# A change to a kernel

A Trainium2 kernel in raw Bass. Each change is traced through the code before it is run; then its result is given, and at the end why.

## The inputs

From the reference program:

~~~python
D_MODEL = 1024
BATCH = 1
SEQ = 512
DEPTH = 2
MEM_LEN = 256
GRID_W = 64
CHUNK = 128
Q_BLOCK = 128
EPS = 1e-6
GM_GROUPS = 4
GM_GROUP_DIM = 128
GM_WIDTH = GM_GROUPS * GM_GROUP_DIM
HEAD_DIM = 64
N_Q_HEADS = 8
N_KV_HEADS = 2
Q_PER_KV = N_Q_HEADS // N_KV_HEADS
ATT_WIDTH = N_Q_HEADS * HEAD_DIM
KV_WIDTH = N_KV_HEADS * HEAD_DIM
ROPE_THETA = 10000.0
MIX_WIDTH = GM_WIDTH + ATT_WIDTH
IN_WIDTH = 2 * GM_WIDTH + ATT_WIDTH + 2 * KV_WIDTH
SPLITS = (GM_WIDTH, 2 * GM_WIDTH, 2 * GM_WIDTH + ATT_WIDTH, 2 * GM_WIDTH + ATT_WIDTH + KV_WIDTH)
X_HEADS = 4
X_HEAD_DIM = D_MODEL // X_HEADS
N_EXPERTS = 16
EC_FACTOR = 2
EXPERT_FF = 1024
PLE_DIM = 256
N_EVEN = (DEPTH + 1) // 2
N_ODD = DEPTH // 2
RWKV_HEADS = 8
RWKV_HEAD_DIM = 64
RWKV_WIDTH = RWKV_HEADS * RWKV_HEAD_DIM
DECAY_RANK = 64
ICLR_RANK = 64
GATE_RANK = 128
RWKV_SHIFT_COLS = 3 * RWKV_WIDTH + DECAY_RANK + ICLR_RANK
RWKV_COLS = RWKV_SHIFT_COLS + GATE_RANK
RWKV_GN_EPS = 64e-5
HYENA_COLS = 3 * HYENA_WIDTH
def setup_inputs(seed=0):
    out = dict(first_inputs(seed))
    for name, value in second_inputs(seed + 1).items():
        if name != "x":
            out[name + "_2"] = value
    return out
def setup_inputs(seed=0):
    import zlib
    import numpy as np
    out = dict(_drawn_inputs(seed))
    spreads = {}
    factors = {'xattn_norm_g': 4.101,
     'mem_norm_g': 3.825,
     'rwkv_w_up_2': 2.758,
     'rwkv_a0_2': 6.008,
     'rwkv_ln_w_2': 8.0,
     'rwkv_ln_b_2': 8.0,
     'hy_f_freq_2': 2.73,
     'na_norm_2': 8.0,
     'na_q_g_2': 8.0,
     'na_k_g_2': 8.0,
     'na_rpb_2': 8.0,
     'ffn_norm_2': 4.071,
     'ffn_conv_b_2': 4.104,
     'ple_norm_2': 150.154}
    for name, (base, spread) in spreads.items():
        noise = np.random.default_rng([zlib.crc32(name.encode()), seed]).standard_normal(out[name].shape)
        drawn = base * np.exp(spread * noise) if base else spread * noise
        out[name] = jnp.asarray(drawn.astype(out[name].dtype))
    for name, factor in factors.items():
        out[name] = (out[name] * factor).astype(out[name].dtype)
    return out
~~~

## The kernel

This version passes the check below. Parts that the changes do not touch are left out, as marked.

~~~python
import math
from contextlib import ExitStack, contextmanager
import numpy as np
import concourse.bass as bass
from concourse import mybir
F32 = mybir.dt.float32
F32R = mybir.dt.float32r
U32 = mybir.dt.uint32
ALU = mybir.AluOpType
ACT = mybir.ActivationFunctionType
AX_X = mybir.AxisListType.X
P = 128
T = 512
D = 1024
KT = D // P
TT = T // P
BANK = 512
EPS = 1e-6
GRID_W = 64
MEM = 256
HEAD = 64
# ... lines 22 to 36 left out
        self.landed = [ctx.enter_context(nc.semaphore(f"weights_landed{i}")) for i in range(slots + lent)]
# ... lines 38 to 40 left out
        self.tiles = [tile[:, i, :] for i in range(slots)] + [None] * lent
# ... lines 42 to 48 left out
    def lend(self, tiles, until, at=0):
# ... lines 50 to 52 left out
        src, n = self.pieces[0]
        to, src = (a.rearrange("p (k n) -> p k n", n=n)[:, :, cols] for a in (self.tiles[0][:, 0:src.shape[1]], src))
# ... lines 55 to 83 left out
        src, cols = self.pieces[i]
# ... lines 85 to 88 left out
    made = 0
    def sbuf(self, ctx, name, shape, dtype=F32):
        self.made += 1
        return ctx.enter_context(self.nc.sbuf_tensor(f"{name}_{self.made}", shape, dtype))
# ... lines 93 to 102 left out
    def link(ins):
        count[0] += 1
        ins.then_inc(sem, 1)
        eng.wait_ge(sem, count[0])
        return ins
# ... lines 108 to 112 left out
    for _, h, _, n in piece_shapes(rows, cols, tall, wide):
# ... lines 114 to 123 left out
    def __init__(self, src, rows, outs_of, evac, engine, n_tok=T, gain=None, norm=None, made_by=None, wait_made=None,
                 lag=0, after=None, tall=KT, made_at=None, view=None):
        self.view = view or ((lambda a: a), (lambda a: a))
        self.staggered = False
        self.src, self.rows, self.outs_of, self.evac, self.engine = src, rows, outs_of, evac, engine
        self.n_tok, self.gain, self.norm, self.made_by, self.wait_made = n_tok, gain, norm, made_by, wait_made
        self.lag, self.after, self.tall, self.made_at = lag, after or {}, tall, made_at
        self.outs = [o for outs in outs_of for o in outs]
        self.bank, self.ordinal, self.whole, self.unit = ({} for _ in range(4))
class Norm:
    def __init__(self, src, tiles, inv_n, n_tok=T, by_token=False, gain=None, square_at=0, spread_at=0, root_at=None,
                 made_by=None, wait_made=None, keep=None, weight=None, eps=0):
        self.keep, self.weight, self.eps = keep, weight, eps
        self.src, self.tiles, self.inv_n, self.n_tok, self.by_token = src, list(tiles), inv_n, n_tok, by_token
# ... lines 138 to 151 left out
    def __init__(self, K, ctx, jobs, norms, sems, slots=9, banks=8):
        self.K, self.ring, self.jobs, self.norms, self.slots, self.banks = K, K.ring, jobs, norms, slots, banks
# ... lines 154 to 162 left out
        if any(n.keep is None for n in norms):
# ... lines 164 to 169 left out
        self.units, self.tiles, piece = [], [], self.ring.fed
# ... lines 171 to 198 left out
        block, holder = 0, [-1] * self.BLOCKS
        made = bank = lo = 0
# ... lines 201 to 235 left out
        self.squares = []
# ... lines 237 to 337 left out
        link = linker(act, self.alink)
# ... lines 339 to 382 left out
        link = linker(dve, self.dlink)
# ... lines 384 to 431 left out
        link = linker(pool, self.plink)
# ... lines 433 to 517 left out
        block, sems = ctx.enter_context(stage(nc, *Chain.SEMS, *names))
# ... lines 519 to 521 left out
        def _(sp):
            if first is not None:
                first(sp)
            K.ring.feed(sp, C.n_pieces)
            if then is not None:
                then(sp)
        @block.tensor
        def _(pe):
            C.tensor(pe)
        @block.scalar
        def _(act):
            C.scalar(act)
        @block.vector
        def _(dve):
            C.vector(dve)
        @block.gpsimd
        def _(pool):
            C.gpsimd(pool)
def spread_heads(pe, K, to, scale):
    for t in range(TT):
        for h in range(2):
            ins = pe.matmul(to[HALF * h:HALF * h + HALF, t * P:(t + 1) * P], scale[:, t, h:h + 1].to_broadcast([P, HALF]),
                            K.ident, start=True, stop=True)
    return ins
def sum_heads(pe, K, to, src):
    for t in range(TT):
        ins = pe.matmul(to[:, 2 * t:2 * t + 2], src[:, t * P:(t + 1) * P], K.ones_head[:, 0:P:HALF], start=True, stop=True)
    return ins
def head_norms(K, parts, fold=False, load=None):
# ... lines 551 to 553 left out
    QUAD, LANES = 4, 32
    quads = n // QUAD
    with ExitStack() as ctx:
# ... lines 557 to 559 left out
        block, (squared, summed, rooted, turned, inverse, spread, scaled) = ctx.enter_context(stage(
            nc, "squared", "squares_summed", "roots_ready", "roots_turned", "inverse_roots_ready", "roots_spread", "scaled"))
        SUMS, TURN, SPREAD = 0, 2, 4
        @block.sync
        def _(sp):
            if load is not None:
                load(sp)
            K.ring.feed(sp, 0)
# ... lines 568 to 629 left out
def attention(K, heads, n_keys, q_of, k_of, v_of, out_of, scale, window=False):
# ... lines 631 to 635 left out
    with ExitStack() as ctx:
# ... lines 637 to 639 left out
        st = K.sbuf(ctx, "softmax_stats", [P, 3, 4])
# ... lines 641 to 707 left out
        def _(dve):
            link = linker(dve, dlink)
            def row_max(i):
# ... lines 711 to 735 left out
        def _(act):
            def copy(i):
                act.wait_ge(turned, i + 1)
                h, qt = divmod(i, TT)
                if h >= 2 and qt == 0:
                    act.wait_ge(out_ready, n_d * (h - 1))
                act.copy(probT[:, h % 2, :, qt * P:(qt + 1) * P], ps_t(i).rearrange("p (s q) -> p s q", q=P))\
                    .then_inc(turned_kept, 1)
# ... lines 744 to 773 left out
def residual(K):
    return dict(evac=lambda i, dve, ps, link, r: dve.tensor_tensor(K.x[:, i, :], ps, K.x[:, i, :], ALU.add),
# ... lines 776 to 782 stand in the diff
    rows = lambda a: slice(HALF * a, HALF * a + HALF)
    beside = {0: ("rotate", 1), 2: ("gate", 0), 3: ("rotate", 2), 4: ("gate", 1), 5: ("gate", 2), 7: ("rotate", 3),
              8: ("gate", 3)}
    nth = {j: m for m, j in enumerate(sorted(beside))}
# ... lines 787 to 793 stand in the diff
        roots = K.sbuf(ctx, "head_roots", [P, 5, TT, 2])
        sq = K.sbuf(ctx, "gate_squares", [P, T])
        mix = K.sbuf(ctx, "mixed", [P, T])
# ... lines 797 to 816 stand in the diff
            K.ring.feed(sp, 0)
        @block.scalar
        def _(act):
            link = linker(act, alink)
            def gain(m):
                act.wait_ge(squared, m + 1)
                i = order[m]
                act.activation(qk[:, i, :], qk[:, i, :], ACT.Copy, scale=k_gain if i == KEY else q_gain).then_inc(scaled, 1)
            def exponential(j):
# ... lines 826 to 829 left out
                for a in range(2):
                    act.activation(prob[:, b, a, :], K.psum[:, 2 * (j % 2) + a, :], ACT.Exp, bias=st[:, b, 2 + a:3 + a],
                                   scale=q_root[:, 0, j // TT, j % TT, a:a + 1],
                                   accum_out=st[:, b, 4 + a:5 + a]).then_inc(exp_done, 1)
            def copy(j):
# ... lines 835 to 838 left out
                for a in range(2):
# ... lines 840 to 845 stand in the diff
                link(act.activation(sq[:, :], v[:, t, :], ACT.Square, accum_out=gs[:, 0, t:t + 1]))
# ... lines 847 to 855 stand in the diff
            for j in range(n):
                if j + 1 < n:
                    exponential(j + 1)
                copy(j)
        @block.tensor
        def _(pe):
# ... lines 862 to 868 stand in the diff
            def blend(g):
                if g == 0:
                    pe.wait_ge(gate_landed, 32)
                    pe.wait_ge(v_normed, TT)
                for t in range(TT):
                    ins = pe.matmul(K.psum[:, SIDE, t * P:(t + 1) * P], v[:, t, g * P:(g + 1) * P], ws[:, g, :],
                                    start=True, stop=True)
                ins.then_inc(mixed, 1)
# ... lines 877 to 894 left out
            def out(j):
# ... lines 896 to 900 left out
                if qt == 0 and p == 2:
                    pe.wait_ge(freed, 2 + len(beside))
# ... lines 903 to 910 left out
            ins.then_inc(values_turned, 1)
            sums(0)
            sums(1)
            swap(KEY)
            sums(2)
            swap(0)
# ... lines 917 to 936 stand in the diff
            link = linker(dve, dlink)
            for m, i in enumerate(order):
                dve.tensor_tensor(squares[:, i, :], qk[:, i, :], qk[:, i, :], ALU.mult).then_inc(squared, 1)
            def rotate(i, m):
                k = order.index(i)
                dve.wait_ge(scaled, k + 1)
                link(dve.tensor_tensor(part[:, 0, :], qk[:, i, :], tab[:, 0, :], ALU.mult))
                dve.wait_ge(swapped, k + 1)
                dve.tensor_tensor(part[:, 1, :], K.psum[:, swap_bank(i), :], tab[:, 1, :], ALU.mult).then_inc(freed, 1)
                dve.wait_ge(freed, m + 1)
# ... lines 947 to 951 left out
            def gate(g, m):
                dve.wait_ge(mixed, g + 1)
                dve.scalar_tensor_tensor(out=mix[:, :].rearrange("p (n i) -> p n i", n=TT),
                                         in0=K.psum[:, SIDE, :].rearrange("p (n i) -> p n i", n=TT),
                                         scalar=gate_gain[:, g:g + 1], in1=bs[:, g:g + 1, :].to_broadcast([P, TT, P]),
                                         op0=ALU.mult, op1=ALU.add).then_inc(freed, 1)
                dve.wait_ge(freed, m + 1)
                link(dve.tensor_tensor(u[:, g, :], u[:, g, :], mix[:, :], ALU.mult))
            def row_max(j):
                b = j % 3
                p, qt = divmod(j, TT)
                dve.wait_ge(scores, j + 1)
                link(dve.reduce_max(st[:, b, MAX], K.psum[:, 2 * (j % 2):2 * (j % 2) + 2, :], AX_X))
                dve.tensor_tensor(st[:, b, NMAX], st[:, b, MAX], q_root[:, 1, p, qt, :], ALU.mult).then_inc(nmax_ready, 1)
# ... lines 966 to 987 stand in the diff
                dve.wait_ge(exp_done, 2 * (j + 1))
                link(dve.reciprocal(st[:, b, INV], st[:, b, SUM]))
                for a in range(2):
                    dve.tensor_scalar(prob[:, b, a, :], prob[:, b, a, :], st[:, b, 6 + a:7 + a], None, ALU.mult)\
# ... lines 992 to 996 left out
                if j in beside:
                    what, i = beside[j]
                    (rotate if what == "rotate" else gate)(i, 2 + nth[j])
            keep(pairs - 1)
def first_half(K, l):
    nc = K.nc
    c = lambda name, n: K.cols(name, l, n)
    with ExitStack() as ctx:
        both = K.sbuf(ctx, "branches", [P, KT, T])
        u, att, o = both[:, 0:4, :], both[:, 4:8, :], both
        with ExitStack() as inner:
            qk = K.sbuf(inner, "qk", [P, 5, T])
            vv = K.sbuf(inner, "vv", [P, TT, P])
            q_root = K.sbuf(inner, "q_roots", [P, 2, 4, TT, 2])
# ... lines 1011 to 1016 stand in the diff
                    if i < 12:
# ... lines 1018 to 1023 left out
                def into(u_done):
# ... lines 1025 to 1028 left out
                    here = K.x_here if l == 0 else None
                    norm = Norm(stream(K), range(KT), 1.0 / D, by_token=True, spread_at=2, wait_made=here)
# ... lines 1031 to 1039 stand in the diff
            v = K.sbuf(inner, "v", [P, MEM // P, D])
            def keep_memory(i, eng, ps, link, r):
# ... lines 1042 to 1045 left out
            def around():
# ... lines 1047 to 1056 left out
                back = Job(lambda t: both[:, t, :], D, [columns_of(D)], tall=4, made_at=lambda t: 5 if t < 4 else 7,
# ... lines 1058 to 1065 left out
            attention(K, dict(n=4, k_pieces=2, d_pieces=2, d_width=P, out_base=lambda h_: 0), MEM,
# ... lines 1067 to 1069 left out
                      out_of=lambda h_, d: o[:, 2 * h_ + d, :], scale=(D // 4) ** -0.5)
        experts(K, l, o)
class Experts:
    GATE, UP, TURN, ROWS, MISC = 0, 1, 2, 3, 4
# ... lines 1074 to 1076 left out
        self.K, self.l, self.both, self.ring = K, l, both, K.ring
# ... lines 1078 to 1080 left out
        self.total = K.sbuf(ctx, "sum_of_squares", [P, T])
# ... lines 1082 to 1096 left out
    def project(self):
        K = self.K
# ... lines 1099 to 1127 left out
        def load(sp):
            sp.dma_start(self.router[:, :, :], K.dram["w_router"][self.l].rearrange("p (k e) -> p k e", e=N_EXPERTS))\
                .then_inc(self.landed, 16)
        chain(K, make, "tables_landed", "router_ready", "x_turned", "hi_kept", "lo_kept", first=load, slots=8, banks=5)
    def run(self):
        K, nc, ring = self.K, self.K.nc, self.K.ring
        NE, GROUP = N_EXPERTS, self.GROUP
        W = GROUP * CAP
        psum = K.psum
        with ExitStack() as ctx:
# ... lines 1138 to 1142 left out
            st = K.sbuf(ctx, "router_stats", [P, 6, TT])
# ... lines 1144 to 1171 left out
            def _(sp):
                sp.dma_start(places[:, :], K.dram["places"]).then_inc(landed, 16)
                ring.feed(sp, 6 * NE)
            @block.gpsimd
            def _(pool):
                pool.memset(ones_row[:, :], 1.0).then_inc(ones_made, 1)
                gain = K.cols("final_norm_g", 0, KT)
                pool.tensor_tensor(K.final_gain, gain, K.cols("mix_norm_2", 0, KT), ALU.mult).then_inc(columns_made, 1)
                pool.tensor_tensor(K.final_weight, gain, gain, ALU.mult).then_inc(columns_made, 1)
# ... lines 1181 to 1438 left out
        def _(sp):
            K.ring.feed(sp, 0)
            sp.wait_ge(K.rwkv_landed, 48)
        @block.gpsimd
        def _(pool):
            pool.memset(K.resets, 1.0).then_inc(made, 1)
            pool.wait_ge(made, 1)
            pool.memset(chunks(K.resets)[:, :, 0:1], 0.0).then_inc(made, 1)
            pool.wait_ge(made, 2)
# ... lines 1448 to 1461 left out
        def _(act):
            act.activation(sg[:, :], z[:, 13, :], ACT.Sigmoid).then_inc(alink, 1)
            for d in range(2):
                act.wait_ge(mixed, d + 1)
                act.activation(wa[0:HALF, d, :], wa[0:HALF, d, :], ACT.Tanh).then_inc(alink, 1)
# ... lines 1467 to 1469 left out
        self.K, self.hp, self.z, self.wa, self.lora, self.x, self.w, self.norms = K, hp, z, wa, lora, x, w, norms
# ... lines 1471 to 1473 left out
        self.bias = rest[:, 26 + hp:27 + hp]
        self.tiles = ((XM, 4 + hp), (XR, hp), (XV, 8 + hp))
# ... lines 1476 to 1478 left out
        self.scaled, self.mixed, self.proj, self.gates, self.csum = sems
    def part_2(self, sems):
        self.squared, self.keyed, self.factors, self.keys, self.made, self.ssum, self.rooted = sems
# ... lines 1482 to 1501 left out
        for a, (slot, bias) in enumerate(((XQ, "rwkv_w0_2"), (XA, "rwkv_a0_2"))):
# ... lines 1503 to 1506 left out
        back = (lambda a: a) if d == 0 else (lambda a: a[:, ::-1])
# ... lines 1508 to 1549 left out
        def _(sp):
            K.ring.feed(sp, 0)
        @block.tensor
        def _(pe):
            early.low_rank(pe, 0, 0)
            early.low_rank(pe, 1, 2)
            early.sums(pe, 4)
# ... lines 1557 to 1584 left out
    squares, products = ([w[d][:, i, :] for d in range(2)] for i in (AM, VAL))
# ... lines 1586 to 1593 left out
        def _(sp):
            K.ring.feed(sp, 0)
# ... lines 1596 to 1613 left out
        def _(act):
            link = linker(act, alink)
            for d in range(2):
                act.activation(gamma[d], C[d], ACT.Exp, scale=-DECAY).then_inc(exps, 1)
                act.activation(rho[d], C[d], ACT.Exp, scale=DECAY).then_inc(exps, 1)
            for d in range(2):
                act.wait_ge(turned, 2)
                link(act.copy(w[d][:, VT, :], K.psum[:, 1 + d, :]))
# ... lines 1622 to 1667 left out
        def _(sp):
            K.ring.feed(sp, 0)
# ... lines 1670 to 1686 left out
        def _(act):
            for i, (slot, _, _, _) in enumerate(ops):
                for d in range(2):
                    if by_act[i]:
                        act.wait_ge(ready, 2 * i + d + 1)
                        act.activation(w[d][:, slot, :], K.psum[:, 2 * (i % 4) + d, :], ACT.Copy,
                                       scale=-1.0 if slot == BTT else 1.0).then_inc(akept, 1)
# ... lines 1694 to 1713 left out
        def _(pool):
            pool.wait_ge(kept, 2)
            for d in range(2):
                pool.tensor_tensor(chunks(w[d][:, AM, :]), chunks(w[d][:, AT, :]), over_chunks(c64(K, M_LEVEL + 1)),
                                   ALU.mult).then_inc(masked, 1)
            pool.wait_ge(masked, 2)
# ... lines 1720 to 1730 left out
        def _(sp):
            K.ring.feed(sp, 0)
        @block.gpsimd
        def _(pool):
            for m in range(1, levels):
                for d in range(2):
                    pool.wait_ge(y_ready, 2 * (m - 1) + d + 1)
                    pool.tensor_tensor(chunks(w[d][:, AM, :]), chunks(w[d][:, AT, :]),
                                       over_chunks(c64(K, M_LEVEL + 1 + m)), ALU.mult).then_inc(masked, 1)
# ... lines 1740 to 1813 left out
        def _(sp):
            K.ring.feed(sp, 0)
        @block.gpsimd
        def _(pool):
            for d in range(2):
                pool.memset(state[d], 0.0).then_inc(zeroed, 1)
# ... lines 1820 to 1922 left out
def rwkv_finish(K, y, bonus, g_up, sg, tmp, gated):
    inv = 1.0 / HEAD
    with ExitStack() as ctx:
        scale = K.sbuf(ctx, "group_scales", [P, 4, TT, 2])
        block, (means, centred, var, root, inverse, spread, gates, dlink, squared, signal_gated) = ctx.enter_context(stage(
            K.nc, "means_ready", "centred", "variances_ready", "roots_ready", "inverse_roots_ready", "roots_spread",
            "gates_ready", "dve_link", "squared", "signal_gated"))
        @block.sync
        def _(sp):
            K.ring.feed(sp, 0)
# ... lines 1933 to 1946 left out
        def _(act):
            for t in range(4):
                act.wait_ge(centred, t + 1)
                act.activation(tmp[:, t, :], y[:, t, :], ACT.Square).then_inc(squared, 1)
            act.wait_ge(var, 4)
            act.activation(scale[:, :, :, :].rearrange("p i t h -> p (i t h)"), K.psum[:, 7, 0:8 * TT], ACT.Sqrt,
                           bias=K.eps[:, 1:2], scale=inv).then_inc(root, 1)
        @block.gpsimd
        def _(pool):
            v, x1 = gated
            for c in range(4):
                pool.tensor_tensor(v[:, c, :], v[:, c, :], x1[:, c, :], ALU.mult).then_inc(signal_gated, 1)
            pool.wait_ge(signal_gated, 4)
# ... lines 1960 to 1977 left out
def load_rwkv(K, spare, pack):
    def load(sp):
        sp.dma_start(pack[:, 0:NETWORK], K.dram["filter_network"]).then_inc(K.network_landed, 16)
        lora, g_up = spare[:, 0:2, :], spare[:, 2, :]
        sp.dma_start(lora[0:HALF, :, :], K.dram["rwkv_w_up_2"].rearrange("d r c -> r d c")).then_inc(K.rwkv_landed, 16)
        sp.dma_start(lora[HALF:P, :, :], K.dram["rwkv_a_up_2"].rearrange("d r c -> r d c")).then_inc(K.rwkv_landed, 16)
        sp.dma_start(g_up, K.dram["rwkv_g_up_2"]).then_inc(K.rwkv_landed, 16)
# ... lines 1985 to 1989 left out
        lora, g_up, K.resets = spare[:, 0:2, :], spare[:, 2, :], spare[:, 3, :]
# ... lines 1991 to 2010 left out
class Convolution:
    def __init__(self, K, ctx, w, b, to, n, first, centred, convolved):
        self.raw = K.sbuf(ctx, "before_convolution", [P, 3, T])
        self.w, self.b, self.to, self.n, self.first = w, b, to, n, first
# ... lines 2015 to 2024 left out
    def sides(self, m, dve, link):
        o, src = self.to(m), self.raw[:, m % 3, :]
        dve.wait_ge(self.centred, m + 1)
        link(dve.scalar_tensor_tensor(out=o[:, 1:T], in0=src[:, 0:T - 1], scalar=self.w[0][:, m:m + 1], in1=o[:, 1:T],
                                      op0=ALU.mult, op1=ALU.add))
        dve.scalar_tensor_tensor(out=o[:, 0:T - 1], in0=src[:, 1:T], scalar=self.w[2][:, m:m + 1],
                                 in1=o[:, 0:T - 1], op0=ALU.mult, op1=ALU.add).then_inc(self.convolved, 1)
# ... lines 2032 to 2038 left out
def filtered_signal(K, x0, v, pack, out):
    nc = K.nc
    with ExitStack() as ctx:
# ... lines 2042 to 2044 left out
        hid, arg = pack[:, NETWORK:NETWORK + T // 2], pack[:, NETWORK + T // 2:NETWORK + T]
# ... lines 2046 to 2053 stand in the diff
        even = K.sbuf(ctx, "even_sums", [P, 4, 512])
# ... lines 2055 to 2071 stand in the diff
        @block.sync
        def _(sp):
            for a in range(2):
                sp.dma_start(dft[:, a], K.dram["dft"][a].rearrange("(t p) f -> p t f", p=P)).then_inc(dft_landed, 16)
            sp.dma_start(decay[:, :, :], K.dram["decay"].rearrange("(t p) c -> p t c", p=P)).then_inc(decay_landed, 16)
            for a in range(2):
                sp.dma_start(idft[:, a], K.dram["idft"][a].rearrange("(t p) f -> p t f", p=P)).then_inc(idft_landed, 16)
            K.ring.feed(sp, 0)
        @block.tensor
        def _(pe):
            def network(i):
# ... lines 2083 to 2086 left out
                for h in range(2):
                    mine = slice(HALF * h, HALF * h + F_EMB) if i == 0 else half(h)
                    ins = pe.matmul(K.psum[half(h), NETWORK_BANK, 0:T // 2], ws[mine, i, :],
                                    feats[mine, :] if i == 0 else hid[mine, :], start=True, stop=True)
# ... lines 2091 to 2104 stand in the diff
                        ins = pe.matmul(pair(i, odd), dft[:, a, t, f * P:(f + 1) * P], src[:, t, :], start=j == 0, stop=j == 1)
                    ins.then_inc(ready, 1)
            def make_taps():
                pe.wait_ge(sines, 3)
                for n in range(8):
                    j, a, odd = n // 4, n // 2 % 2, n % 2
                    if n >= 3:
                        pe.wait_ge(decayed, n - 2)
                    pe.matmul(K.psum[:, TAP_BANK[n % 3], :], hid[half(odd), j * P:(j + 1) * P], w4[half(odd), a, :],
                              start=True, stop=True).then_inc(made, 1)
            def back(f, cs):
                for c in cs:
# ... lines 2117 to 2122 left out
                    if f == 1:
                        ins.then_inc(sums_ready, 1)
# ... lines 2125 to 2133 left out
            network(2)
            transform(1)
# ... lines 2136 to 2151 stand in the diff
        @block.scalar
        def _(act):
            def sine(i):
                act.wait_ge(reduced, i + 1)
                act.activation(hid, arg, ACT.Sin).then_inc(sines, 1)
            def keep_even(i):
                act.wait_ge(ready, 2 * i + 1)
# ... lines 2159 to 2192 stand in the diff
            def reduce(i):
                b = K.cols(f"hy_f_b{i + 1}_2", 0, 1)
                dve.wait_ge(product, i + 1)
                link(dve.tensor_scalar(arg, K.psum[:, NETWORK_BANK, 0:T // 2], b, K.cols("hy_f_freq_2", 0, 1),
                                       ALU.add, ALU.mult))
# ... lines 2198 to 2202 left out
            def split(i):
                of, f, a = transforms[i]
                dve.wait_ge(even_kept, i + 1)
                dve.wait_ge(ready, 2 * i + 2)
                dve.tensor_tensor(spec[:, f, of, a, 0, :], even[:, i % 4, :], pair(i, 1), ALU.add).then_inc(odd_kept, 1)
                dve.tensor_tensor(spec[:, f, of, a, 1, :], even[:, i % 4, :], pair(i, 1), ALU.subtract).then_inc(odd_kept, 1)
            def multiply(f, cols):
# ... lines 2210 to 2214 left out
                link(dve.tensor_tensor(sr, sr, si, ALU.add))
                link(dve.tensor_tensor(si, part[:, 0, :, cols], part[:, 1, :, cols], ALU.subtract))
# ... lines 2217 to 2243 stand in the diff
            multiply(0, slice(0, 512))
            split(6)
            split(7)
            dve.wait_ge(odd_kept, 16)
            for h in range(2):
                multiply(1, slice(256 * h, 256 * (h + 1)))
            dve.wait_ge(root, 1)
            link(dve.reciprocal(scale[:, 1, :], scale[:, 0, :]))
            dve.wait_ge(biased, 4)
            for c in range(4):
                dve.wait_ge(sums_ready, c + 1)
# ... lines 2255 to 2316 left out
def near_attention(K, q, k, v, table, landed, pairs=8):
# ... lines 2318 to 2322 left out
    with ExitStack() as ctx:
        prob = K.sbuf(ctx, "probs", [P, 4, 2, W])
        probT = K.sbuf(ctx, "probs_t", [P, 2, TT, 2, 2, P])
        st = K.sbuf(ctx, "softmax_stats", [P, 4, 6])
        block, (scores, dlink, biased, exp_done, prob_ready, turned, turned_kept, out_ready, out_kept) = ctx.enter_context(
            stage(nc, "scores_ready", "dve_link", "scores_biased", "exp_done", "probs_ready", "probs_turned", "turned_kept",
                  "output_ready", "output_kept"))
        SUM, INV = (slice(2 * i, 2 * i + 2) for i in (1, 2))
        @block.sync
        def _(sp):
            K.ring.feed(sp, 0)
            for p in range(2, pairs):
                sp.wait_ge(biased, 2 * TT * (p - 1))
                load_bias(K, sp, table, landed, p)
        @block.tensor
        def _(pe):
            def score(j):
# ... lines 2340 to 2342 left out
                for a in range(2):
                    tiles = k[rows(a), p, :].rearrange("p (s t) -> p s t", t=P)
# ... lines 2345 to 2420 left out
            def copy(j):
                p, qt = divmod(j, TT)
                act.wait_ge(turned, j + 1)
                if p >= 2 and qt == 0:
                    act.wait_ge(out_ready, p - 1)
                act.copy(probT[:, p % 2, qt].rearrange("p a s q -> p (a s q)"), K.psum[:, 4 + j % 2, :])\
                    .then_inc(turned_kept, 1)
# ... lines 2428 to 2435 left out
        landed = [ctx.enter_context(K.nc.semaphore(f"bias_landed{i}")) for i in range(2)]
# ... lines 2437 to 2442 left out
def second_block(K):
    nc = K.nc
    names = ("centred", "convolved", "gelu_done", "multiplied", "gate_done", "embedded")
    with ExitStack() as ctx:
# ... lines 2447 to 2477 left out
        def load(l, p):
            return lambda sp: sp.dma_start(p[:, :, :], K.dram["p_2"][l].rearrange("(k p) t -> p k t", p=P))\
                .then_inc(K.p_landed, 16)
        with ExitStack() as inner:
            p = K.sbuf(inner, "p", [P, 2, T])
            def keep_qkv(i, eng, ps, link, r):
                cut = lambda a: a.rearrange("p (c r) -> p c r", c=GRID_W)
                if i < 2 * KT:
                    root = by_rows(r[0])
# ... lines 2487 to 2493 left out
            def upto_attention(*sems):
                back = Job(lambda t: ya[:, t, :] if t < 4 else u[:, t, :], D, [feature(), feature()], **residual(K))
# ... lines 2496 to 2507 left out
        with ExitStack() as inner:
            p = K.sbuf(inner, "p", [P, 2, T])
            def upto_end(*sems):
                back = Job(lambda t: q[:, t, :], D, [feature(), feature()], **residual(K))
# ... lines 2512 to 2537 left out
def build(nc, dram, out):
    K = Core()
    K.nc, K.dram, K.out = nc, dram, out
    layout, n_cols = column_layout()
    with ExitStack() as ctx:
        K.psum = ctx.enter_context(nc.psum_tensor("psum", [P, 8, BANK], F32))
        K.x = ctx.enter_context(nc.sbuf_tensor("x", [P, KT, T], F32))
        const = ctx.enter_context(nc.sbuf_tensor("constants", [P, N_CONST * P], F32))
        cols = ctx.enter_context(nc.sbuf_tensor("columns", [P, n_cols], F32))
        eps = ctx.enter_context(nc.sbuf_tensor("eps", [P, 5], F32))
        final = ctx.enter_context(nc.sbuf_tensor("final_columns", [P, 2, KT], F32))
        K.final_gain, K.final_weight = final[:, 0, :], final[:, 1, :]
        K.ident, K.ones, K.ones_head, K.swap = (const[:, i * P:(i + 1) * P] for i in range(4))
        K.const = const
        K.eps = eps
# ... lines 2553 to 2555 left out
        K.cols = column
        K.network_landed = ctx.enter_context(nc.semaphore("filter_network_landed"))
        K.rwkv_landed = ctx.enter_context(nc.semaphore("rwkv_weights_landed"))
        x_landed = [ctx.enter_context(nc.semaphore(f"x_landed{t}")) for t in range(KT)]
        columns_landed = ctx.enter_context(nc.semaphore("columns_landed"))
        K.constants_landed, K.constants_awaited = ctx.enter_context(nc.semaphore("constants_landed")), False
# ... lines 2562 to 2565 left out
        K.x_here = x_here
        def x_tile(sp, t):
            sp.dma_start(K.x[:, t, :], dram["x"][t * P:(t + 1) * P, :]).then_inc(x_landed[t], 16)
        def load_rest(sp):
            for t in range(1, KT):
                x_tile(sp, t)
            K.ring.begin(sp, slice(P, SLOT_COLS))
            sp.dma_start(const[:, :], dram["constants"]).then_inc(K.constants_landed, 16)
            K.ring.feed(sp, 0)
# ... lines 2575 to 2580 stand in the diff
        K.ring = Ring(nc, ctx, first_pieces + second_pieces, RING, RING_1 + LENT)
        with ExitStack() as first:
            more = first.enter_context(nc.sbuf_tensor("weight_ring_first", [P, RING_1, KT * SLOT_COLS], F32))
            K.ring.lend([more[:, i, :] for i in range(RING_1)], len(first_pieces))
            K.mem = K.sbuf(first, "memory", [P, KT, MEM])
            with stage(nc, "made") as (block, (made,)):
                @block.sync
                def _(sp):
                    sp.dma_start(cols[:, :], dram["columns"]).then_inc(columns_landed, 16)
                    x_tile(sp, 0)
                    K.ring.begin(sp, slice(0, P))
                @block.gpsimd
                def _(pool):
                    for i, v in enumerate((EPS, GN_EPS, 0.0, 1e-12, HEAD * EPS)):
                        pool.memset(eps[:, i:i + 1], v).then_inc(made, 1)
                    pool.wait_ge(made, 5)
# ... lines 2597 to 2599 left out
def weight_pieces(dram):
# ... lines 2601 to 2610 left out
    first, out = out, []
# ... lines 2612 to 2637 left out
def rope_tables():
# ... lines 2639 to 2684 left out
        put("k_norm_g", l, np.tile(a["k_norm_g"][l], 2))
# ... lines 2686 to 2698 left out
        first = np.clip(c - 8, 0, GRID_W - 16)
# ... lines 2700 to 2761 left out
~~~

## The check

Each version is built for the chip and then run in the instruction-level simulator with its race detector on. The run must end, and the outputs must be finite and agree with the reference within bounds. A version can fail by a data race, a semaphore race, a deadlock, NaN or inf, wrong values, a read of memory that it has not written, or a refusal by the build. The simulator fills memory that was never written with NaN and refuses most reads of bytes that still belong to an earlier tile.

## Change 1, to the kernel above

~~~diff
--- before.py
+++ after.py
@@ -776,7 +776,7 @@
                 engine=lambda i: "dve")
 def stream(K):
     return lambda k: K.x[:, k, :]
-def gate_and_attention(K, l, u, v, values, vv, qk, q_root, gate_gain, q_gain, k_gain, scale, out_of, pairs=4):
+def gate_and_attention(K, l, u, v, values, vv, qk, q_root, gate_gain, q_gain, k_gain, scale, out_of, tab, pairs=4):
     nc = K.nc
     n, KEY = pairs * TT, pairs
     order = (KEY,) + tuple(range(pairs))
@@ -787,7 +787,6 @@
     with ExitStack() as ctx:
         ws = K.sbuf(ctx, "spatial_weights", [P, 4, P])
         bs = K.sbuf(ctx, "spatial_bias", [P, 4, P])
-        tab = K.sbuf(ctx, "rope_tables", [P, 2, T])
         part = K.sbuf(ctx, "rope_parts", [P, 2, T])
         squares = K.sbuf(ctx, "head_squares", [P, 5, T])
         gs = K.sbuf(ctx, "gate_stats", [P, 3, TT])
@@ -797,20 +796,20 @@
         prob = K.sbuf(ctx, "probs", [P, 3, 2, T])
         probT = K.sbuf(ctx, "probs_t", [P, 2, 2, TT, T])
         st = K.sbuf(ctx, "softmax_stats", [P, 3, 8])
-        (block, (rope_landed, gate_landed, v_root, v_normed, mixed, values_turned, squared, summed, scaled, root, inverse,
+        (block, (gate_landed, v_root, v_normed, mixed, values_turned, squared, summed, scaled, root, inverse,
                  spread, swapped, freed, key_ready, rotated, dlink, alink, scores, nmax_ready, exp_done, prob_ready, turned,
                  turned_kept, out_ready, out_kept)) = ctx.enter_context(stage(
-                     nc, "rope_landed", "gate_landed", "v_root_ready", "v_normed", "mixed_ready", "values_turned",
+                     nc, "gate_landed", "v_root_ready", "v_normed", "mixed_ready", "values_turned",
                      "heads_squared", "heads_summed", "heads_scaled", "roots_ready", "inverse_roots_ready", "roots_spread",
                      "swapped", "side_bank_free", "key_ready", "queries_rotated", "dve_link", "act_link", "scores_ready",
                      "neg_max_ready", "exp_done", "probs_ready", "probs_turned", "turned_kept", "output_ready",
                      "output_kept"))
-        SIDE, VALUES, SWAP, OUT = 7, 6, {KEY: 4, 0: 5}, (6, 6, 7, 6)
+        SIDE, VALUES, SPREAD, KEY_SUMS, SWAP, OUT = 7, 6, 2, 3, {KEY: 4, 0: 5}, (6, 6, 7, 6)
+        sums_bank = lambda i: KEY_SUMS if i == KEY else SIDE
         swap_bank = lambda i: SWAP.get(i, SIDE)
         MAX, NMAX, SUM, INV = (slice(2 * i, 2 * i + 2) for i in range(4))
         @block.sync
         def _(sp):
-            sp.dma_start(tab[:, :, :], K.dram["rope"].rearrange("(a p) t -> p a t", p=P)).then_inc(rope_landed, 16)
             sp.dma_start(ws[:, :, :], K.dram["gm_w_s"][l].rearrange("j (g i) -> j g i", g=4)).then_inc(gate_landed, 16)
             src = K.dram["gm_b_s"][l:l + 1, :].to_broadcast([P, 512])
             sp.dma_start(bs[:, :, :], src.rearrange("p (g i) -> p g i", g=4)).then_inc(gate_landed, 16)
@@ -840,6 +839,11 @@
                     ins = act.copy(probT[:, p % 2, a, :, qt * P:(qt + 1) * P],
                                    K.psum[:, 4 + a, :].rearrange("p (s q) -> p s q", q=P))
                 ins.then_inc(turned_kept, 1)
+            def head_roots(n_summed, tiles):
+                act.wait_ge(summed, n_summed)
+                act.activation(roots[:, tiles].rearrange("p i t h -> p (i t h)"),
+                               K.psum[:, sums_bank(tiles.start), 2 * TT * tiles.start:2 * TT * tiles.stop], ACT.Sqrt, bias=K.eps[:, 0:1],
+                               scale=1.0 / HEAD).then_inc(root, 1)
             gain(0)
             gain(1)
             for t in range(TT):
@@ -847,9 +851,8 @@
             for m in range(2, 5):
                 gain(m)
             act.activation(gs[:, 1, :], gs[:, 0, :], ACT.Sqrt, bias=K.eps[:, 0:1], scale=1.0 / 512).then_inc(v_root, 1)
-            act.wait_ge(summed, 5)
-            act.activation(roots[:, :, :, :].rearrange("p i t h -> p (i t h)"), K.psum[:, SIDE, 0:10 * TT], ACT.Sqrt,
-                           bias=K.eps[:, 0:1], scale=1.0 / HEAD).then_inc(root, 1)
+            head_roots(1, slice(KEY, KEY + 1))
+            head_roots(5, slice(0, KEY))
             act.wait_ge(values_turned, 1)
             act.copy(vv[:, :, :], K.psum[:, VALUES, :].rearrange("p (t f) -> p t f", f=P))
             exponential(0)
@@ -862,7 +865,7 @@
             def sums(m):
                 i = order[m]
                 pe.wait_ge(squared, m + 1)
-                sum_heads(pe, K, K.psum[:, SIDE, 2 * TT * i:2 * TT * (i + 1)], squares[:, i, :]).then_inc(summed, 1)
+                sum_heads(pe, K, K.psum[:, sums_bank(i), 2 * TT * i:2 * TT * (i + 1)], squares[:, i, :]).then_inc(summed, 1)
             def swap(i):
                 pe.wait_ge(scaled, order.index(i) + 1)
                 pe.matmul(K.psum[:, swap_bank(i), :], K.swap, qk[:, i, :], start=True, stop=True).then_inc(swapped, 1)
@@ -917,20 +920,22 @@
             sums(3)
             sums(4)
             pe.wait_ge(inverse, 1)
-            spread_heads(pe, K, K.psum[:, SIDE, :], roots[:, KEY]).then_inc(spread, 1)
+            spread_heads(pe, K, K.psum[:, SPREAD, :], roots[:, KEY]).then_inc(spread, 1)
             pe.wait_ge(key_ready, 1)
             score(0)
             score(1)
             for j in range(n):
                 if j + 2 < n:
                     score(j + 2)
+                if j in beside:
+                    pe.wait_ge(freed, 2 + nth[j])
+                    if j == 0:
+                        pe.wait_ge(root, 2)
+                    what, i = beside[j]
+                    (swap if what == "rotate" else blend)(i)
                 turn(j)
                 if j:
                     out(j - 1)
-                if j in beside:
-                    pe.wait_ge(freed, 2 + nth[j])
-                    what, i = beside[j]
-                    (swap if what == "rotate" else blend)(i)
             out(n - 1)
         @block.vector
         def _(dve):
@@ -966,22 +971,24 @@
             def keep(p):
                 dve.wait_ge(out_ready, p + 1)
                 dve.tensor_copy(out_of(p), K.psum[:, OUT[p], :]).then_inc(out_kept, 1)
-            dve.wait_ge(rope_landed, 16)
+            dve.wait_ge(K.rope_landed, 16 * (l + 1))
             rotate(KEY, 0)
             rotate(0, 1)
             dve.wait_ge(root, 1)
-            dve.reciprocal(roots[:, :, :, :], roots[:, :, :, :]).then_inc(inverse, 1)
-            dve.wait_ge(inverse, 1)
-            dve.tensor_scalar(q_root[:, 0], roots[:, 0:4], scale, None, ALU.mult)
-            link(dve.tensor_scalar(q_root[:, 1], roots[:, 0:4], -scale, None, ALU.mult))
-            dve.wait_ge(spread, 1)
-            dve.tensor_tensor(qk[:, KEY, :], qk[:, KEY, :], K.psum[:, SIDE, :], ALU.mult).then_inc(key_ready, 1)
-            row_max(0)
-            row_max(1)
+            dve.reciprocal(roots[:, KEY], roots[:, KEY]).then_inc(inverse, 1)
             dve.wait_ge(v_root, 1)
             link(dve.reciprocal(gs[:, 2, :], gs[:, 1, :]))
             for t in range(TT):
                 dve.tensor_scalar(v[:, t, :], v[:, t, :], gs[:, 2, t:t + 1], None, ALU.mult).then_inc(v_normed, 1)
+            dve.wait_ge(spread, 1)
+            dve.tensor_tensor(qk[:, KEY, :], qk[:, KEY, :], K.psum[:, SPREAD, :], ALU.mult).then_inc(key_ready, 1)
+            dve.wait_ge(root, 2)
+            dve.reciprocal(roots[:, 0:KEY], roots[:, 0:KEY]).then_inc(inverse, 1)
+            dve.wait_ge(inverse, 2)
+            dve.tensor_scalar(q_root[:, 0], roots[:, 0:KEY], scale, None, ALU.mult)
+            link(dve.tensor_scalar(q_root[:, 1], roots[:, 0:KEY], -scale, None, ALU.mult))
+            row_max(0)
+            row_max(1)
             dve.wait_ge(gate_landed, 32)
             for j in range(n):
                 b = j % 3
@@ -1011,6 +1018,11 @@
             with ExitStack() as short:
                 v = K.sbuf(short, "v", [P, TT, 512])
                 values = K.sbuf(short, "values", [P, T])
+                tab = K.sbuf(short, "rope_tables", [P, 2, T])
+                def load(sp):
+                    if l == 0:
+                        K.load_rest(sp)
+                    sp.dma_start(tab[:, :, :], K.dram["rope"].rearrange("(a p) t -> p a t", p=P)).then_inc(K.rope_landed, 16)
                 def evac(i, eng, ps, link, r):
                     if i < 4:
                         return eng.tensor_tensor(u[:, i, :], ps, r[0], ALU.mult)
@@ -1031,9 +1043,9 @@
                     return [Job(stream(K), D, [feature(), by_token(TT), feature(), feature(256)],
                                 evac, lambda i: "act" if 4 <= i < 12 else "dve", gain=c("mix_norm_g", KT), norm=norm,
                                 lag=2, after={"act": gelu}, wait_made=here)], [norm]
-                chain(K, into, "gelu_done", first=K.load_rest if l == 0 else None)
+                chain(K, into, "gelu_done", first=load)
                 gate_and_attention(K, l, u, v, values, vv, qk, q_root, c("gm_v_norm_g", 4), c("q_norm_g", 1),
-                                   c("k_norm_g", 1), HEAD ** -0.5, lambda p: att[:, p, :])
+                                   c("k_norm_g", 1), HEAD ** -0.5, lambda p: att[:, p, :], tab)
         with ExitStack() as inner:
             q = K.sbuf(inner, "q", [P, KT, T])
             k = K.sbuf(inner, "k", [P, KT, MEM])
@@ -2046,8 +2058,8 @@
         turns = K.sbuf(ctx, "whole_turns", [P, T // 2])
         decay = K.sbuf(ctx, "decay", [P, TT, 512])
         taps = K.sbuf(ctx, "taps", [P, 2 * TT, 512])
-        squares = K.sbuf(ctx, "tap_squares", [P, 4, 512])
-        total = K.sbuf(ctx, "tap_square_sums", [P, 512])
+        squares = K.sbuf(ctx, "tap_squares", [P, 2 * TT, 512])
+        sums = squares[:, 0, :]
         st = K.sbuf(ctx, "signal_by_token", [P, TT, 512])
         dft, idft = K.sbuf(ctx, "dft_tables", [P, 2, TT, T // 2]), K.sbuf(ctx, "idft_tables", [P, 2, 2, T])
         spec = K.sbuf(ctx, "spectra", [P, 2, 2, 2, 2, 512])
@@ -2055,17 +2067,17 @@
         part = K.sbuf(ctx, "spectrum_parts", [P, 2, 2, 512])
         scale = K.sbuf(ctx, "filter_scale", [P, 2, 4])
         block, (dft_landed, idft_landed, decay_landed, turned, kept, product, reduced, sines, made, decayed, squared, added,
-                sides_made, ready, even_kept, odd_kept, products_made, summed, root, biased, sums_ready,
+                added_kept, folded, differed, ready, even_kept, odd_kept, products_made, summed, root, biased, sums_ready,
                 dlink) = ctx.enter_context(stage(
                     nc, "dft_landed", "idft_landed", "decay_landed", "signal_turned", "signal_kept", "product_ready",
                     "argument_reduced", "sine_ready", "taps_ready", "taps_decayed", "taps_squared", "squares_added",
-                    "sides_made", "sums_ready", "even_kept", "odd_kept", "products_made", "squares_summed", "root_ready",
+                    "squares_kept", "sides_added", "sides_subtracted", "sums_ready", "even_kept", "odd_kept", "products_made", "squares_summed", "root_ready",
                     "signal_biased", "result_ready", "dve_link"))
         SIGNAL, TAPS = 1, 0
         transforms = [(SIGNAL, f, a) for f in range(2) for a in range(2)] + [(TAPS, f, a) for f in range(2) for a in range(2)]
         half = lambda h: slice(HALF * h, HALF * h + HALF)
         pair = lambda i, odd: K.psum[:, 2 * (i % 2) + odd, :]
-        TAP_BANK, NETWORK_BANK = (4, 5, 6), 7
+        TAP_BANK, NETWORK_BANK, LANES, SUM_BANK = (4, 5, 6), 7, 32, 6
         def tap(n):
             j, a, odd = n // 4, n // 2 % 2, n % 2
             return a * TT + 2 * odd + j
@@ -2091,14 +2103,14 @@
                 ins.then_inc(product, 1)
             def transform(i):
                 of, f, a = transforms[i]
-                src = st if of == SIGNAL else taps[:, a * TT:(a + 1) * TT, :]
+                src = st if of == SIGNAL else (decay, taps[:, TT:, :])[a]
                 if i == 0:
                     pe.wait_ge(dft_landed, 32)
                     pe.wait_ge(kept, TT)
                 if i >= 2:
                     pe.wait_ge(odd_kept, 2 * (i - 1))
                 if of == TAPS:
-                    pe.wait_ge(sides_made, 4 * (a + 1))
+                    pe.wait_ge((folded, differed)[a], TT)
                 for odd in range(2):
                     for j in range(2):
                         t = 2 * odd + j
@@ -2136,16 +2148,22 @@
             make_taps()
             for i in range(2, 8):
                 transform(i)
-            pe.wait_ge(added, 8)
+            for m in range(8):
+                lane = m % 4
+                ins = pe.matmul(K.psum[LANES * lane:LANES * (lane + 1), NETWORK_BANK, :], K.ones[:, 0:LANES], squares[:, m, :],
+                                start=m < 4, stop=m >= 4)
+            ins.then_inc(added, 1)
+            pe.wait_ge(added_kept, 1)
             for c in range(4):
-                ins = pe.matmul(K.psum[:, NETWORK_BANK, c:c + 1], total[:, c * P:(c + 1) * P], K.ones[:, 0:1],
-                                start=True, stop=True)
+                ins = pe.matmul(K.psum[:, SUM_BANK, c:c + 1], sums[:, c * P:(c + 1) * P], K.ones[:, 0:1], start=True, stop=True)
             ins.then_inc(summed, 1)
             pe.wait_ge(idft_landed, 32)
+            pe.wait_ge(products_made, 1)
+            back(0, (2,))
             pe.wait_ge(odd_kept, 16)
-            pe.wait_ge(products_made, 1)
+            back(0, (0, 1))
             pe.wait_ge(root, 1)
-            back(0, range(4))
+            back(0, (3,))
             for h in range(2):
                 pe.wait_ge(products_made, h + 2)
                 back(1, (2 * h, 2 * h + 1))
@@ -2159,34 +2177,27 @@
                 if i >= 4:
                     act.wait_ge(odd_kept, 2 * (i - 3))
                 act.copy(even[:, i % 4, :], pair(i, 0)).then_inc(even_kept, 1)
+            sine(0)
             for t in range(TT):
                 act.wait_ge(turned, t + 1)
                 act.copy(st[:, t, :], K.psum[:, t, :]).then_inc(kept, 1)
-            sine(0)
             sine(1)
             keep_even(0)
             sine(2)
             keep_even(1)
             for n in range(8):
                 act.wait_ge(decayed, n + 1)
-                if n >= 4:
-                    act.wait_ge(added, n - 3)
-                act.activation(squares[:, n % 4, :], taps[:, tap(n), :], ACT.Square).then_inc(squared, 1)
+                act.activation(squares[:, n, :], taps[:, tap(n), :], ACT.Square).then_inc(squared, 1)
             for c in range(4):
                 act.activation(v[:, c, :], v[:, c, :], ACT.Copy, scale=K.cols("hy_bias_2", 0, 4)[:, c:c + 1])\
                     .then_inc(biased, 1)
             for i in range(2, 8):
                 keep_even(i)
+            act.wait_ge(added, 1)
+            act.copy(sums, K.psum[:, NETWORK_BANK, :]).then_inc(added_kept, 1)
             act.wait_ge(summed, 1)
-            act.activation(scale[:, 0, :], K.psum[:, NETWORK_BANK, 0:4], ACT.Sqrt, bias=K.eps[:, 0:1]).then_inc(root, 1)
-        @block.gpsimd
-        def _(pool):
-            pool.wait_ge(squared, 2)
-            pool.tensor_tensor(total[:, :], squares[:, 0, :], squares[:, 1, :], ALU.add).then_inc(added, 2)
-            for n in range(2, 8):
-                pool.wait_ge(squared, n + 1)
-                pool.wait_ge(added, n)
-                pool.tensor_tensor(total[:, :], total[:, :], squares[:, n % 4, :], ALU.add).then_inc(added, 1)
+            act.activation(scale[:, 0, :], K.psum[:, SUM_BANK, 0:4], ACT.Sqrt, bias=K.eps[:, 0:1], scale=1.0 / LANES)\
+                .then_inc(root, 1)
         @block.vector
         def _(dve):
             link = linker(dve, dlink)
@@ -2217,27 +2228,36 @@
                 first, second = spec[:, f, SIGNAL, :, 0, cols], spec[:, f, SIGNAL, :, 1, cols]
                 link(dve.tensor_tensor(spec[:, f, TAPS, :, 0, cols], first, second, ALU.add))
                 dve.tensor_tensor(spec[:, f, TAPS, :, 1, cols], first, second, ALU.subtract).then_inc(products_made, 1)
+            def taps_of(n):
+                dve.wait_ge(made, n + 1)
+                dve.tensor_tensor(taps[:, tap(n), :], K.psum[:, TAP_BANK[n % 3], :], decay[:, tap(n) % TT, :], ALU.mult)\
+                    .then_inc(decayed, 1)
+            def fold(t):
+                dve.tensor_tensor(decay[:, t, :], taps[:, t, :], taps[:, TT + t, :], ALU.add).then_inc(folded, 1)
             reduce(0)
             dve.wait_ge(sines, 1)
             reduce(1)
+            split(0)
             dve.wait_ge(sines, 2)
             reduce(2)
-            split(0)
             split(1)
             dve.wait_ge(decay_landed, 16)
-            for n in range(8):
-                dve.wait_ge(made, n + 1)
-                dve.tensor_tensor(taps[:, tap(n), :], K.psum[:, TAP_BANK[n % 3], :], decay[:, tap(n) % TT, :], ALU.mult)\
-                    .then_inc(decayed, 1)
-            dve.wait_ge(squared, 8)
+            for n in range(6):
+                taps_of(n)
+            dve.wait_ge(decayed, 4)
+            dve.wait_ge(squared, 3)
             link(dve.memset(taps[0:1, TT, :], 0.0))
-            for t in range(TT):
-                dve.tensor_tensor(taps[:, t, :], taps[:, t, :], taps[:, TT + t, :], ALU.add).then_inc(sides_made, 1)
+            fold(0)
+            fold(2)
+            taps_of(6)
+            taps_of(7)
+            dve.wait_ge(decayed, 8)
+            fold(1)
+            fold(3)
+            for m, t in enumerate((0, 2, 1, 3)):
+                dve.wait_ge(squared, (4, 4, 8, 8)[m])
+                dve.tensor_tensor(taps[:, TT + t, :], taps[:, TT + t, :], taps[:, t, :], ALU.subtract).then_inc(differed, 1)
             split(2)
-            for t in range(TT):
-                dve.wait_ge(sides_made, t + 1)
-                dve.scalar_tensor_tensor(out=taps[:, TT + t, :], in0=taps[:, TT + t, :], scalar=2.0, in1=taps[:, t, :],
-                                         op0=ALU.mult, op1=ALU.subtract).then_inc(sides_made, 1)
             for i in (3, 4, 5):
                 split(i)
             dve.wait_ge(odd_kept, 12)
@@ -2575,6 +2595,7 @@
             sp.dma_start(K.mem[:, :, :], dram["mem"].rearrange("(k p) t -> p k t", p=P)).then_inc(K.mem_landed, 16)
         K.load_rest = load_rest
         K.p_landed = ctx.enter_context(nc.semaphore("embedding_landed"))
+        K.rope_landed = ctx.enter_context(nc.semaphore("rope_landed"))
         K.mem_landed = ctx.enter_context(nc.semaphore("memory_landed"))
         K.stored = ctx.enter_context(nc.semaphore("result_stored"))
         first_pieces, second_pieces = weight_pieces(dram)
~~~

### Trace

**Step 1, the hunks in order.**
- The `gate_and_attention` signature gains `tab`. The local `rope_tables` buffer, its DMA and its stage semaphore go.
- New names are `SPREAD` = bank 2, `KEY_SUMS` = bank 3 and `sums_bank`.
- ACT: `head_roots` splits one square root into key (bank 3) and queries (bank 7).
- PE: the key spread goes to bank 2. The `beside` work moves ahead of `turn(j)`, with a wait for `root` 2 at j = 0.
- DVE: `K.rope_landed`, a split reciprocal, and v normalised before the spread wait.
- `first_half`: `tab` is allocated and loaded in the chain's `load`.
- `filtered_signal`: `squares` has 8 slots, `total` goes, `sums` aliases slot 0, and the semaphores are renamed.
- The Pool sums become PE sums in bank 7, with a second sum in bank 6.
- The sides go to `decay` (sum) and `taps[TT:]` (difference).
- `back(0, …)` is split as (2), (0, 1), (3). `sine(0)`, `split(0)` and the tap order move.
- `build`: semaphore `K.rope_landed`.

**Step 2, rope tables.** `load` issues `tab[:, :, :]` with +16 on `K.rope_landed`, which only this DMA raises. DVE waits for `16 * (l + 1)`, so 16 at l = 0, before the first read in `rotate(KEY, 0)`. `tab` lives in `short`, outside both stages, so its bytes stay reserved from the DMA to the last rotate. The unpack and the name list each lose their first entry. The semaphore exists in `build` before any stage shown uses it.

**Step 3, key sums.** `order` is (4, 0, 1, 2, 3). `sums(0)` writes bank 3, columns 32:40; `head_roots(1, slice(4, 5))` reads 2·4·4 = 32 to 40 there, 8 values into `roots[:, 4:5]`. The queries fill bank 7, columns 0:32, read after `summed` 5. Could PE be writing the bank that ACT reads? During the first read PE writes bank 7, or swaps, not bank 3. The second read follows all five sums. Each sum matmul has start and stop, so cleared bits cost nothing.

**Step 4, banks 2 and 3 against the scores.** `score(1)` owns banks 2 and 3. PE first waits for `key_ready` 1, raised by the DVE multiply that reads bank 2. That multiply follows `spread` 1, then `inverse` 1, then `root` 1, which ACT raised after reading bank 3. Both reads are complete by then.

**Step 5, bank 7 at j = 0.** `swap(1)` writes bank 7. Is the query square root finished with it? `pe.wait_ge(root, 2)` stands directly before. DVE no longer reads bank 7 for the spread, so nothing else is owed.

**Step 6, q_root.** DVE waits for `root` 2, inverts `roots[:, 0:KEY]`, waits for `inverse` 2, writes both halves and links the second, then `row_max(0)`. ACT reads `q_root[:, 0]` only after the row maxima. The key reciprocal touches slot 4 while ACT writes slots 0:4, which are disjoint. PE's `inverse` 1 can only be the key's, since DVE raises it first.

**Step 7, can the moved `beside` wait deadlock?** The ordinals for j = 0, 2, 3, 4, 5, 7, 8 are 0 to 6.
- At j = 0 `freed` 2 comes from the two early rotates.
- At j = 3 PE needs 4, raised in DVE's j = 2 iteration. That can want `score(4)`, which PE issued at j = 2, and `turn(2)` is not behind the new wait.
- At j = 4 PE needs 5 from DVE's j = 3. A `keep(0)` there would need `out(3)`, issued after `turn(4)`, which needs probabilities of DVE's j = 4; the old order would have hung too, so `keep(0)` is later.
- At j = 8 PE needs 8 from DVE's j = 7, whose `score(9)` went out at PE's j = 7.
- `out` for p = 2 uses bank 7 and waits for `freed` 9, raised at DVE's j = 8; by then PE has issued `blend(3)` and `out(7)`.

The waits form no cycle. Lines 992 to 996 are left out.

**Step 8, sine and split order.** ACT now runs `sine(0)` before the signal copies. It needs `reduced` 1, hence network 0. The turns write banks 0 to 3 and network 0 bank 7; the only printed wait on `kept` is in `transform(0)`. The PE prologue is partly left out. `split(0)` needs `even_kept` 1 and `ready` 2. ACT reaches `keep_even(0)` after `sine(1)`, fed by `reduce(1)`, which DVE issued first; `transform(0)` must precede the printed `network(2)`, `transform(1)`.

**Step 9, tap slots.** `tap(n)` for n = 0..7 gives 0, 2, 4, 6, 1, 3, 5, 7, and decay slots 0, 2, 0, 2, 1, 3, 1, 3. `fold(0)` and `fold(2)` overwrite decay 0 and 2 while n = 6, 7 still need 1 and 3. No needed slot is lost. `decayed` 4 covers taps 0, 2, 4, 6. The memset of tap 4 waits for `squared` 3, which is n = 2, and is linked before `fold(0)`. `decayed` 8 precedes `fold(1)` and `fold(3)`.

**Step 10, differences.** Formerly 2B − (A + B) = B − A; now `taps[TT+t] - taps[t]`, the same. Slots 4 and 6 need squares n = 2, 3 (wait 4); slots 5 and 7 need n = 6, 7 (wait 8). The folds that read slots 4 and 6 are earlier on DVE than `taps_of(7)`, so `decayed` 8 covers them; for slots 5 and 7 no wait covers `fold(1)` and `fold(3)`, but each difference itself reads the slot that it overwrites in place, and these writes after reads likely pass. PE waits for `folded` 4 or `differed` 4 before reading any slot.

**Step 11, sum of squares.** PE lost `added` 8. Are the squares complete? `transform(5)` waits for `differed` 4, and DVE waited for `squared` 8 before that. Each lane sums m and m + 4 into 32 equal rows, with start only for m < 4. "PSUM — Partial Sum Buffer" in the Trainium skill makes the clearing per bank × quadrant, so four open groups in bank 7 are independent. Output starts 0, 32, 64, 96 are legal. Bank 7's last DVE read precedes `sines` 3. The second sum over 128 rows is 32 times the total, and `scale=1.0 / LANES` undoes it before eps.

**Step 12, reuse of slot 0 and bank 6.** ACT writes `sums` after `added`, when PE has read slot 0; PE waits for `added_kept`. Bank 6's last tap, n = 5, was read by DVE before `folded` 4. ACT waits on `added` after `keep_even(7)`, which needs `odd_kept` 8 only, so no cycle forms.

**Step 13, `back(0, (2,))` before `root`.** If column 2 used bank 6, it would collide with ACT's square root. The bank line is left out. The kept `odd_kept` 16 in front of (0, 1) protects banks 0 to 3, so a plain 4 + c does not fit; a spacing of two banks puts column 2 in 4 or 5 and column 3 in 6 or 7, behind `root`. This stays unproved.

**Step 14, space.** `squares` grows 8 KiB and `total` frees 2 KiB: 6 KiB more. The chain stage carries 4 KiB more. Neither total can be formed from the printed lines.

**Step 15, weighing.** No fault appears in the printed lines. The riskiest new access is the bank 6 sum beside the early `back(0, (2,))`, closed only by inference from the `odd_kept` wait; next is `swap(1)` into bank 7, closed by `pe.wait_ge(root, 2)`. The forecast is a pass, with the unseen bank line and the space total as the remaining doubt.

Verdict before the run: it passes the check (chance of passing: 82 in 100).

### Result

The version passed the check. It also gave the right result on a Trainium2 chip.

## Why change 1 passed

A near version failed with a data race:

~~~text
PsumBankConflict: PSUM bank conflict (core 0): Activation READ(psum) and the earlier PE WRITE(psum) both use PSUM bank 7, partitions 0-31, and nothing orders them: the earlier instruction is PE instruction #459 and engine Activation is only synchronized with PE instructions through #441.
Prior Instruction I-977 :  PE Matmult out=[dt.float32@psum_set+3614:[[4096, 128], [1, 2]]] in=[dt.float32@constants_set+256:[[1280, 128], [64, 2]], dt.float32@head_squares_21_set+1920:[[2560, 128], [1, 128]]] start_tensor_calc=True stop_tensor_calc=True tile_size=(128, 128) tile_position=(0, 0)  update:S[heads_summed]++1
[cut]
~~~

From that version to this one (the hunks that bear on the fault; 5 others are left out):

~~~diff
--- before.py
+++ after.py
@@ -805,5 +805,6 @@
                      "neg_max_ready", "exp_done", "probs_ready", "probs_turned", "turned_kept", "output_ready",
                      "output_kept"))
-        SIDE, VALUES, SPREAD, SWAP, OUT = 7, 6, 2, {KEY: 4, 0: 5}, (6, 6, 7, 6)
+        SIDE, VALUES, SPREAD, KEY_SUMS, SWAP, OUT = 7, 6, 2, 3, {KEY: 4, 0: 5}, (6, 6, 7, 6)
+        sums_bank = lambda i: KEY_SUMS if i == KEY else SIDE
         swap_bank = lambda i: SWAP.get(i, SIDE)
         MAX, NMAX, SUM, INV = (slice(2 * i, 2 * i + 2) for i in range(4))
@@ -842,5 +843,5 @@
                 act.wait_ge(summed, n_summed)
                 act.activation(roots[:, tiles].rearrange("p i t h -> p (i t h)"),
-                               K.psum[:, SIDE, 2 * TT * tiles.start:2 * TT * tiles.stop], ACT.Sqrt, bias=K.eps[:, 0:1],
+                               K.psum[:, sums_bank(tiles.start), 2 * TT * tiles.start:2 * TT * tiles.stop], ACT.Sqrt, bias=K.eps[:, 0:1],
                                scale=1.0 / HEAD).then_inc(root, 1)
             gain(0)
@@ -865,5 +866,5 @@
                 i = order[m]
                 pe.wait_ge(squared, m + 1)
-                sum_heads(pe, K, K.psum[:, SIDE, 2 * TT * i:2 * TT * (i + 1)], squares[:, i, :]).then_inc(summed, 1)
+                sum_heads(pe, K, K.psum[:, sums_bank(i), 2 * TT * i:2 * TT * (i + 1)], squares[:, i, :]).then_inc(summed, 1)
             def swap(i):
                 pe.wait_ge(scaled, order.index(i) + 1)
~~~

The easiest place to break is the early key square root. `head_roots(1, slice(KEY, KEY + 1))` waits only for the first sum, while PE still has four query sums to issue.

`sums_bank = lambda i: KEY_SUMS if i == KEY else SIDE` puts the key sum in bank 3 and the queries in bank 7, so ACT reads a bank that those sums never touch. Bank 3 is next used by the scores, behind `key_ready`, which depends on that root through `inverse` and `spread`.

The near version had `K.psum[:, SIDE, ...]` in both places. Its message names bank 7 and the `head_squares` operand at +1920, which is 3·512 + 384: tile 3, last token block. The output at +3614 is 7·512 + 30. That is the last matmul of `sums(4)`. ACT was ordered only through #441, and the 18 instructions to #459 match four sums of four matmuls plus two swaps, so #441 ends `sums(0)`.

ACT's columns 32:40 did not overlap columns 0:32. The deciding rule is on the PSUM skill page and in the message: two engines on one bank and 32-partition quadrant must be ordered, whatever the columns. `head_roots(5, slice(0, KEY))` reads bank 7 after all five sums, and `pe.wait_ge(root, 2)` holds the later swap.

The trace in hindsight. The forecast was right. Step 3 decided it: the key root reads bank 3 while the query sums go to bank 7. Steps 4 and 5 close the reuse of banks 3 and 7. No conclusion is found false, but step 12 is loose where it says that `keep_even(7)` needs `odd_kept` 8 only: it also waits for `ready` 15 from `transform(7)`, which waits for `odd_kept` 12. DVE raises that count without waiting for `added`, so there is still no cycle.

Step 13 rested on a guess about the banks of `back`, whose lines are left out. Step 7's placing of `keep(0)` and part of step 8's prologue also rested on left-out lines. Step 14 could form no total.

The result settles the doubts of steps 13 and 14: no conflict was reported at bank 6 and the buffers fit. The chip run gave the right result as well. Step 15 ranked the bank 6 sum as riskiest; the near failure was at the key sums.

To carry over. When a reader of a PSUM bank is moved ahead of later matmuls into that bank, compare the exact semaphore count it waits for with every matmul still to come on the same bank and quadrant; disjoint columns do not separate them.
